# A change to a kernel

A Trainium2 kernel in Tile. Each change is traced through the code before it is run; then its result is given, and at the end why.

## The inputs

From the reference program:

~~~python
D_MODEL = 1024
BATCH = 1
SEQ = 256
DEPTH = 2
CHUNK = 64
N_A_LAYERS = DEPTH // 2
N_B_LAYERS = DEPTH - N_A_LAYERS
GMLP_BLOCK = 128
GMLP_WIDTH = D_MODEL
GMLP_GROUPS = 8
GMLP_GROUP_DIM = GMLP_WIDTH // GMLP_GROUPS
N_HEADS = 16
HEAD_DIM = D_MODEL // N_HEADS
LEFT_CHUNKS = 8
BAND = (LEFT_CHUNKS + 1) * CHUNK
PAD = LEFT_CHUNKS * CHUNK
REL_CLIP = 128
REL_SIZE = 2 * REL_CLIP + 1
D_FF = ((8 * D_MODEL // 3 + 127) // 128) * 128
CONV_WIDTH = 3
EPS = 1e-6
NEG_INF = -1e30
PLE_DIM = 256
SB_HEADS = 8
SB_HEAD_DIM = 64
SB_WIDTH = SB_HEADS * SB_HEAD_DIM
RW_HEADS = 8
RW_HEAD_DIM = 64
RW_WIDTH = RW_HEADS * RW_HEAD_DIM
RW_DECAY_LORA = 64
RW_AAA_LORA = 64
RW_GATE_LORA = 160
RW_GN_EPS = 64e-5
RW_IN = 3 * RW_WIDTH + RW_DECAY_LORA + RW_AAA_LORA + RW_GATE_LORA
HYB_IN = 3 * SB_WIDTH + RW_IN
HYB_OUT = SB_WIDTH + RW_WIDTH
MLA_HEADS = 16
MLA_NOPE = 64
MLA_ROPE = 32
MLA_V = 64
MLA_Q_RANK = 384
MLA_KV_RANK = 256
MLA_DOWN = MLA_Q_RANK + MLA_KV_RANK + MLA_ROPE
def setup_inputs(seed=0):
    out = dict(first_inputs(seed))
    for name, value in second_inputs(seed + 1).items():
        if name != "x":
            out[name + "_2"] = value
    return out
def setup_inputs(seed=0):
    import zlib
    import numpy as np
    out = dict(_drawn_inputs(seed))
    spreads = {}
    factors = {'a_v_norm_g': 5.007,
     'a_b_s': 7.592,
     'kv_norm_g': 8.0,
     'b_norm_g': 8.0,
     'f_conv_b': 5.26,
     'ffn_conv_b_2': 8.0,
     'ple_gate_norm_2': 5.866,
     'rw_a0_2': 4.227,
     'rw_k_k_2': 2.999,
     'rw_ln_w_2': 3.168,
     'rw_ln_b_2': 8.0,
     'mla_q_norm_2': 8.0,
     'mla_kv_norm_2': 5.198}
    for name, (base, spread) in spreads.items():
        noise = np.random.default_rng([zlib.crc32(name.encode()), seed]).standard_normal(out[name].shape)
        drawn = base * np.exp(spread * noise) if base else spread * noise
        out[name] = __import__('jax').numpy.asarray(drawn.astype(out[name].dtype))
    for name, factor in factors.items():
        out[name] = (out[name] * factor).astype(out[name].dtype)
    return out
~~~

## The kernel

This version passes the check below. Parts that the changes do not touch are left out, as marked.

~~~python
import math
from collections import deque
from contextlib import ExitStack, contextmanager
import numpy as np
import concourse.bass as bass
import concourse.tile as tile
from concourse import mybir
F32 = mybir.dt.float32
F32R = mybir.dt.float32r
I32 = mybir.dt.int32
AF = mybir.ActivationFunctionType
ALU = mybir.AluOpType
AX = mybir.AxisListType
PSUM = bass.MemoryType.PSUM
P = 128
S = 256
D = 1024
KD = D // P
FF = 2816
KF = FF // P
CT = 8
LOOK = 2
NEG = -1e30
EPS = 1e-6
# ... lines 25 to 45 left out
NVEC = _n
def _shape_consts():
# ... lines 48 to 77 left out
    cols = np.zeros((P, 8), f)
    cols[:, 0] = inv[i % 16]
    for e, (c0, s0) in enumerate(((64, 96), (32, 0))):
        ph, a, one = np.zeros(P), np.zeros(P), np.ones(P)
# ... lines 82 to 84 left out
        one[c0:c0 + 32] = 0.0
        one[s0:s0 + 32] = 0.0
        cols[:, 1 + 3 * e], cols[:, 2 + 3 * e], cols[:, 3 + 3 * e] = ph, a, one
    c["rope"] = cols
    return c
CONSTS = _shape_consts()
CGROUP = {
    "c0": ["ident", "ones", "hones"],
    "c1": ["sbmask", "anti", "bones", "sel", "reset", "gmask", "amask", "eye64", "lev4", "lev5"],
# ... lines 94 to 107 stand in the diff
        self.nchunks = nchunks
        self.spec = []
        self.chunks = {}
        self.n = 0
        pool = lambda name, bufs, **k: ctx.enter_context(tc.tile_pool(name=name, bufs=bufs, **k))
        self.cp = pool("cp", 1)
        self.hp = pool("hp", 1)
        self.raw = pool("raw", 4)
# ... lines 116 to 121 stand in the diff
        self.pst = pool("pst", 2, space=PSUM)
        self.pso = pool("pso", 1, space=PSUM)
        self.turn = 0
        self.cst = {}
        self.drp = pool("drp", 1, space=bass.MemoryType.DRAM)
# ... lines 127 to 129 left out
    def t(self, pool, shape, tag, dt=F32, **k):
        return pool.tile(shape, dt, tag=tag, name=self.uid(tag), **k)
    def pg(self, shape=(P, 512)):
        return self.t(self.psg, list(shape), "g")
    def ps(self, shape):
        return self.t(self.pss, list(shape), "s")
    def pt(self, shape):
        return self.t(self.pst, list(shape), "t")
    def po(self, shape):
        return self.t(self.pso, list(shape), "o")
    def pa(self, shape=(P, 512)):
        self.turn ^= 1
        return (self.ps if self.turn else self.pt)(shape)
    def mm(self, out, lhsT, rhs, start=True, stop=True):
        self.nc.tensor.matmul(out, lhsT=lhsT, rhs=rhs, start=start, stop=stop, skip_group_check=True)
    def load_consts(self, pool, group):
# ... lines 146 to 149 left out
        for n in CGROUP[group]:
            k = CONSTS[n].shape[1]
            self.cst[n] = ct[:, o:o + k]
            o += k
    def col(self, name, idx=(0,), j=0):
        o = VOFF[name, idx] + j
        return self.vec[:, o:o + 1]
    def cols(self, name, idx=(0,), n=KD):
        o = VOFF[name, idx]
        return self.vec[:, o:o + n]
    def _chunk(self, c):
        if c in self.chunks or c >= self.nchunks:
            return
        nc = self.nc
        raw = self.t(self.raw, [P, CT * P], "raw")
# ... lines 165 to 171 stand in the diff
            nc.vector.tensor_tensor(lo[:, sl], raw[:, sl], hi[:, sl].bitcast(F32), ALU.subtract)
        self.chunks[c] = (hi, lo)
    def w(self, name, idx, k0, cols, n=1):
        i = len(self.spec)
        c, o = divmod(i, CT)
        assert o + n <= CT
        for k in range(c, c + 1 + LOOK):
            self._chunk(k)
        for k in range(n):
            self.spec.append((name, idx, k0, cols(k) if callable(cols) else cols))
        hi, lo = self.chunks[c]
        return hi[:, o * P:(o + n) * P], lo[:, o * P:(o + n) * P]
    def gemm_tile(self, X, ps, name, idx, cols, first=True, k0=0):
        n = len(X)
        for k, (xh, xl) in enumerate(X):
            wh, wl = self.w(name, idx, k0 + k * P, cols)
            self.mm(ps, wh, xh, start=first and k == 0, stop=False)
            self.mm(ps, wh, xl, start=False, stop=False)
            self.mm(ps, wl, xh, start=False, stop=k == n - 1)
    def gemm_rows(self, X, ps2, name, idx, c0, ks=None):
        n = len(X)
        for k in range(*(ks or (0, n))):
            xh, xl = X[k]
            wh, wl = self.w(name, idx, k * P, lambda j: ((c0 + j * P, P),), 4)
            for t in range(2):
                ts = slice(t * P, t * P + P)
                self.mm(ps2[t], xh[:, ts], wh, start=k == 0, stop=False)
# ... lines 199 to 220 stand in the diff
        self.nc.scalar.activation(xh, src, AF.Copy)
        self.nc.vector.tensor_tensor(xl, src, xh.bitcast(F32), ALU.subtract)
        return xh, xl
    def newton(self, x, n, out=None):
        v, sp = self.nc.vector, self.sp
        i = self.t(sp, [P, n], f"nwi{n}", I32)
        j = self.t(sp, [P, n], f"nwj{n}", I32)
        v.tensor_scalar(i, x.bitcast(I32), 1, None, ALU.logical_shift_right)
        v.tensor_scalar(j, i, -1.0, MAGIC, ALU.mult, ALU.add)
        y = j.bitcast(F32)
        a = self.t(sp, [P, n], f"nwa{n}")
        b = self.t(sp, [P, n], f"nwb{n}")
        ys = [self.t(sp, [P, n], f"nwy{n}_{k}") for k in range(3)]
        if out is not None:
            ys[2] = out
        for k in range(3):
            v.scalar_tensor_tensor(a, y, -0.5, y, ALU.mult, ALU.mult)
            v.tensor_tensor(b, a, x, ALU.mult)
            v.scalar_tensor_tensor(ys[k], b, 1.5, y, ALU.add, ALU.mult)
# ... lines 240 to 262 stand in the diff
        dg = self.t(sp, [P, 2, P], "dg")
        for t in range(2):
            nc.vector.tensor_scalar(dg[:, t], self.cst["ident"], rT[:, t:t + 1], None, ALU.mult)
        ps = self.pa([P, S])
        self.mm(ps, self.cst["ones"], dg.rearrange("p a b -> p (a b)"))
        rb = self.t(sp, [P, S], "rb", bufs=4)
        nc.scalar.copy(rb, ps)
        return rb
    def add_h(self, i, ps):
        self.nc.vector.tensor_tensor(self.h[i], ps, self.h[i], ALU.add)
    def proj_residual(self, X, name, idx):
        for i in range(KD):
            ps = self.pg([P, S])
            self.gemm_tile(X, ps, name, idx, ((i * P, P),))
# ... lines 277 to 299 stand in the diff
                ps2 = [self.pg() for _ in range(2)]
                self.gemm_rows(X, ps2, "a_w_in", (0,), D + hf * 512)
                for t in range(2):
                    o = vt[t][:, hf * 512:hf * 512 + 512]
                    a.activation(o, ps2[t], AF.Gelu_apprx_tanh, scale=rT[:, t:t + 1])
                    sq = self.t(p, [P, 512], "vsq")
                    a.activation(sq, o, AF.Square, accum_out=ss[:, hf, t:t + 1])
            x = self.t(p, [P, 2], "vms")
            x2 = self.t(p, [P, 2], "vms2")
            v.tensor_tensor(x, ss[:, 0], ss[:, 1], ALU.add)
            v.tensor_scalar(x2, x, 1.0 / D, EPS, ALU.mult, ALU.add)
            rv = self.newton(x2, 2)
# ... lines 312 to 316 left out
            def gate(g):
                ps = self.pa([P, 2, P])
                for n in range(2):
                    self.mm(ps[:, n], vt[n][:, g * P:g * P + P], ws[:, g])
                s1 = self.t(p, [P, 2, P], "gs1")
                for n in range(2):
                    v.scalar_tensor_tensor(s1[:, n], ps[:, n], self.col("a_v_norm_g", (0,), g), bs[:, g], ALU.mult, ALU.add)
                s2 = self.t(p, [P, S], "gs2")
                v.tensor_tensor(s2, s1.rearrange("p a b -> p (a b)"), us[g], ALU.mult)
                G.append(self.split_plain(s2))
            us = []
            for i in range(KD):
                ps = self.pg([P, S])
                self.gemm_tile(X, ps, "a_w_in", (0,), ((i * P, P),))
                u0 = self.t(p, [P, S], "u0")
                v.tensor_tensor(u0, ps, rb, ALU.mult)
                u = self.t(p, [P, S], "u", bufs=8)
                a.activation(u, u0, AF.Gelu_apprx_tanh)
                us.append(u)
                if i >= 4:
                    gate(2 * (i - 4))
                    gate(2 * (i - 4) + 1)
            self.proj_residual(G, "a_w_out", (0,))
# ... lines 340 to 355 stand in the diff
                ps = self.pg([P, S])
                self.gemm_tile(Xk, ps, "w_kv", (), ((i * P, P),))
                k = self.t(p, [P, S], "k", bufs=3)
                v.tensor_tensor(k, ps, rb, ALU.mult)
                ps = self.pg([P, S])
                self.gemm_tile(Xq, ps, "b_w_q", (0,), ((i * P, P),))
                q = self.t(p, [P, S], "q", bufs=3)
                v.scalar_tensor_tensor(q, ps, 0.125, rb, ALU.mult, ALU.mult)
# ... lines 364 to 368 left out
                W = [self.softmax_head(p, q[r], k[r], bias[:, 2 * (i % 2) + e])
                     for e, r in enumerate((slice(0, 64), slice(64, 128)))]
                self.pv_heads(p, W, [[x[:, i * P + 64 * e:i * P + 64 * e + 64] for x in vv] for e in range(2)],
                              O, (0, 1, 2), "wt", 4)
            self.proj_residual(O, "b_w_o", (0,))
    def softmax_head(self, p, q, k, bias):
        nc = self.nc
        v, a = nc.vector, nc.scalar
        ps = self.ps([P, 384])
# ... lines 378 to 383 left out
        parts = (slice(0, 128), slice(128, 384))
        for i, c in enumerate(parts):
            v.tensor_tensor_reduce(s[:, c], ps[:, c], bias[:, c], -1.0, 3e38, ALU.add, ALU.min, m[:, i:i + 1])
        for i, c in enumerate(parts):
            a.activation(e[:, c], s[:, c], AF.Exp, bias=m[:, i:i + 1], scale=-1.0, accum_out=l[:, i:i + 1])
        rl = self.t(p, [P, 2], "rl", bufs=4)
        v.reciprocal(rl, l)
        pn = self.t(p, [P, 384], "pn", bufs=4)
# ... lines 392 to 398 stand in the diff
            pt = self.pt([P, 384])
            for b, s in enumerate(order):
                nc.tensor.transpose(pt[:, b * P:b * P + P], w[:, s * P:s * P + P], self.cst["ident"])
            wt = self.t(p, [P, 384], tag, bufs=bufs)
            nc.scalar.copy(wt, pt)
            wts.append(wt)
        po = self.po([P, S])
        for b in range(2):
            for e in range(2):
                r = slice(64 * e, 64 * e + 64)
                if b == 0:
# ... lines 410 to 422 stand in the diff
            H = []
            for i in range(KF):
                ps = self.pg([P, 2, S])
                for j in range(2):
                    self.gemm_tile(X, ps[:, j], "f_w_in", (l,), (((j * KF + i) * P, P),), first=j == 0)
                pad = pads[i % 3]
                v.tensor_tensor(pad[:, :, 2:], ps, rb.unsqueeze(1).to_broadcast([P, 2, S]), ALU.mult)
                cc = []
                for j in range(2):
                    cw = lambda k: self.col("f_conv_w", (l, k), j * KF + i)
                    c0 = self.t(p, [P, S], "c0", bufs=3)
                    a.activation(c0, pad[:, j, 2:], AF.Identity, bias=self.col("f_conv_b", (l,), j * KF + i), scale=cw(2))
                    c1 = self.t(p, [P, S], "c1", bufs=3)
                    v.scalar_tensor_tensor(c1, pad[:, j, 1:S + 1], cw(1), c0, ALU.mult, ALU.add)
                    c2 = self.t(p, [P, S], "c2", bufs=4)
                    v.scalar_tensor_tensor(c2, pad[:, j, 0:S], cw(0), c1, ALU.mult, ALU.add)
                    cc.append(c2)
                sg = self.t(p, [P, S], "sg")
                a.activation(sg, cc[1], AF.Silu)
                H.append(self.hidden(p, sg, cc[0]))
            self.proj_residual(H, "f_w_down", (l,))
    def hidden(self, p, x, y):
        pr = self.t(p, [P, S], "pr", bufs=3)
        self.nc.vector.tensor_tensor(pr, x, y, ALU.mult)
        hh = self.t(p, [P, S], "hh", F32R, bufs=KF)
        hl = self.t(p, [P, S], "hl", F32R, bufs=KF)
# ... lines 449 to 473 stand in the diff
            H = []
            for i in range(KF):
                ps = self.pg([P, 2, S])
                for j in range(2):
                    self.gemm_tile(X, ps[:, j], "ffn_w_in_2", (l,), (((j * KF + i) * P, P),), first=j == 0)
                pad = pads[i % 3]
                v.tensor_tensor(pad[:, :, 2:], ps, rb.unsqueeze(1).to_broadcast([P, 2, S]), ALU.mult)
                cw = lambda k: self.col("ffn_conv_w_2", (l, k), i)
                c0 = self.t(p, [P, S], "c0", bufs=3)
                a.activation(c0, pad[:, 1, 2:], AF.Identity, bias=self.col("ffn_conv_b_2", (l,), i), scale=cw(2))
                c1 = self.t(p, [P, S], "c1", bufs=3)
                v.scalar_tensor_tensor(c1, pad[:, 1, 1:S + 1], cw(1), c0, ALU.mult, ALU.add)
                c2 = self.t(p, [P, S], "c2", bufs=3)
                v.scalar_tensor_tensor(c2, pad[:, 1, 0:S], cw(0), c1, ALU.mult, ALU.add)
# ... lines 488 to 498 stand in the diff
        for i in range(KD):
            ps = self.pg([P, S])
            self.gemm_tile(X, ps, "ple_w_proj_2", (l,), ((i * P, P),))
            e = self.t(p, [P, S], "ple_e", bufs=KD)
            a.copy(e, ps)
            E.append(e)
        rT, rb = self.stats(E, D)
        rh = self.t(p, [P, S], "ple_rh")
        v.tensor_scalar(rh, rb, 0.5, None, ALU.mult)
        for i in range(KD):
            v.scalar_tensor_tensor(E[i], E[i], self.col("ple_norm_2", (l,), i), rh, ALU.mult, ALU.mult)
        return E
# ... lines 511 to 518 stand in the diff
            z = self.t(p, [P, S], "ple_z")
            v.tensor_tensor(z, ps, rb, ALU.mult)
            th = self.t(p, [P, S], "ple_t")
            a.activation(th, z, AF.Tanh, scale=0.5)
# ... lines 523 to 535 stand in the diff
        one = lambda name, *sh: self.t(p, list(sh), name, bufs=1)
        c64 = lambda x: x.rearrange("p (c t) -> p c t", t=64)
        half = lambda e: slice(64 * e, 64 * e + 64)
        lora, g2a = b2(512), b2(512)
        g2b = self.t(p, [32, 512], "b2", bufs=NB2)
        for x, n in ((lora, "lora"), (g2a, "g2a"), (g2b, "g2b")):
            a.dma_start(out=x, in_=d[n])
        hw0, ha0, hka, omk = (one(n, P, 4) for n in ("hw0", "ha0", "hka", "omk"))
        v.tensor_scalar(hw0, self.cols("rw_w0_2", n=4), 0.5, None, ALU.mult)
# ... lines 545 to 553 stand in the diff
            g.memset(x[:, 129:130], 1.0)
        E = one("E", P, 4, 4, 65)
        g.memset(E[:, :, :, 0:1], 1.0)
# ... lines 557 to 559 left out
        for i, x in enumerate((dY, dZ)):
# ... lines 561 to 563 left out
        SV = one("SV", P, 4, 4, 2, 64)
        RW0 = 1536
# ... lines 566 to 594 stand in the diff
            v.tensor_scalar(s, s, 0.5, 0.5, ALU.mult, ALU.add)
            R["gl"][i] = s
        def lora_(j):
            js = slice(j * P, j * P + P)
            ps = self.pa([P, S])
            self.mm(ps, lora[0:64, js], R["tw"])
            th = tm()
            a.activation(th, ps, AF.Tanh, scale=0.5, bias=hw0[:, j:j + 1])
            lw = tm()
            v.tensor_scalar(lw, th, -0.5 * CDEC, -0.5 * CDEC, ALU.mult, ALU.add)
            L = tm()
            v.tensor_tensor_scan(L, cst["reset"], lw, 0.0, ALU.mult, ALU.add)
            a.activation(E[:, j, :, 1:65], c64(L), AF.Exp)
            en = f1()
            a.activation(en, L, AF.Exp, scale=-1.0)
            R["ENL"][j] = en
            ps = self.pa([P, S])
            self.mm(ps, lora[64:128, js], R["wal"][64:128])
            ta = f1()
            a.activation(ta, ps, AF.Tanh, scale=0.5, bias=ha0[:, j:j + 1])
            R["TA"][j] = ta
        def kn(j):
            if j == 0:
                R["psn"] = self.po([P, 2, 8])
            sq = tm()
# ... lines 620 to 622 left out
        def knf():
# ... lines 624 to 626 left out
        def prep(j):
# ... lines 628 to 647 left out
        def gp(j):
# ... lines 649 to 651 left out
            for e in range(2):
                ps = self.pa([P, 4, P])
# ... lines 654 to 657 left out
                r2 = half(1 - e)
                v.tensor_tensor(gb[r2], ps[r2, :, 0:64], gm(0)[r2], ALU.mult)
                R["GR"][j, e] = gr
            R["GB"][j] = gb
        bc8 = lambda m: cst[m].unsqueeze(1).to_broadcast([P, 8, 64])
        def am(q):
            ps = self.pa([P, 8, 64])
# ... lines 665 to 671 left out
                (nc.sync, a)[e].dma_start(out=dA[:, e, 8 * q:8 * q + 8], in_=na[half(e)])
            R["MA"][q] = b2(8, 64)
# ... lines 674 to 680 stand in the diff
                (nc.sync, a)[tb % 2].dma_start(out=IA[tb * 32:tb * 32 + 32], in_=blk(dA, tb))
            tf = tp.rearrange("p t s -> p (t s)")
            for t in range(1, 16):
                x = tf[:, 0:t * t].rearrange("p (c s) -> p c s", c=t)
                v.tensor_tensor(x, IA[:, t, 0:t].unsqueeze(1).to_broadcast([P, t, t]),
                                T[:, 0:t, 0:t].rearrange("p s c -> p c s"), ALU.mult)
                v.tensor_reduce(T[:, t, 0:t], x, AX.X, ALU.add)
            v.tensor_copy(TT, T.rearrange("p t s -> p s t"))
            for tb in range(4):
                nc.sync.dma_start(out=blk(dY, tb), in_=T[tb * 32:tb * 32 + 32])
                a.dma_start(out=blk(dZ, tb), in_=TT[tb * 32:tb * 32 + 32])
# ... lines 692 to 696 left out
        def pairs(lhs, rhs):
            ps = self.pa([P, 8, 64])
# ... lines 699 to 705 left out
            v.tensor_tensor(R["W"][q], ps, bc8(f"lev{l}"), ALU.mult)
# ... lines 707 to 715 left out
        def val(j):
# ... lines 717 to 739 left out
        def bv(q):
# ... lines 741 to 748 left out
        def bt(e, i):
# ... lines 750 to 776 left out
        def cs_(c):
# ... lines 778 to 781 left out
            s1 = tm(P, 4, 64)
# ... lines 783 to 801 left out
        def gn(j):
            y = R["y"][j // 2][:, j % 2]
            ps = self.pa([P, S])
            self.mm(ps, cst["bones"], y)
            yc = f1()
            v.scalar_tensor_tensor(yc, ps, -1.0 / 64, y, ALU.mult, ALU.add)
            R["YC"][j] = yc
        def gv(j):
            if j == 0:
                R["psv"] = self.po([P, 2, 8])
            sq = tm()
            a.activation(sq, R["YC"][j], AF.Square)
            for t in range(2):
                self.mm(R["psv"][:, t, 2 * j:2 * j + 2], sq[:, t * P:t * P + P], cst["hones"])
        def gvf():
            x = self.t(p, [P, 16], "kn")
            v.tensor_scalar(x, R["psv"].rearrange("p a b -> p (a b)"), 1.0 / 64, 64e-5, ALU.mult, ALU.add)
            R["rv"] = self.rows(p, self.newton(x, 16))
        def ob(j):
            ps = self.pa([P, S])
            self.mm(ps, cst["sel"][0:8, j * P:j * P + P], R["rv"])
            yn = tm()
            v.tensor_tensor(yn, ps, R["YC"][j], ALU.mult)
            y2 = tm()
# ... lines 826 to 832 stand in the diff
            q = f1()
            v.scalar_tensor_tensor(q, ps, 0.125, rb, ALU.mult, ALU.mult)
            R["qa"][j] = q
        def kv(o, k):
            if k == 0:
                R["ps2"] = [self.pg() for _ in range(2)]
                self.align(4)
            self.gemm_rows(X, R["ps2"], "hyb_w_in_2", (0,), 512 + 512 * o, (k, k + 1))
            if k == KD - 1:
                R["kv"][o] = []
                for t in range(2):
                    x = b2(512)
                    a.activation(x, R["ps2"][t], AF.Copy, scale=rT[:, t:t + 1])
                    R["kv"][o].append(x)
        def jk(j):
            ps = self.pa([P, S])
            for t in range(2):
                self.mm(ps[:, (1 - t) * P:(2 - t) * P], R["kv"][0][t][:, j * P:j * P + P], cst["anti"])
            x = f1()
# ... lines 852 to 859 left out
        def sz(j, e):
            ps = self.ps([P, 384])
            self.mm(ps[:, 0:128], R["qa"][j][half(e), 0:P], R["kr"][j][half(e), P:S])
            self.mm(ps[:, 128:384], R["qa"][j][half(e), P:S], R["kr"][j][half(e)])
            th = st()
            a.activation(th, ps, AF.Tanh, scale=0.5)
            sg = st()
            v.scalar_tensor_tensor(sg, th, 1.0, cst["sbmask"], ALU.add, ALU.mult)
            b = st()
            v.tensor_scalar(b, sg, -1.0, 1.0, ALU.mult, ALU.add)
# ... lines 870 to 872 left out
            w = st()
            v.tensor_tensor(w[:, 0:128], sg[:, 0:128], ex[:, 0:128], ALU.mult)
            v.tensor_tensor(w[:, 128:384], sg[:, 128:384], ex[:, 129:385], ALU.mult)
            R["ST"][j, e] = w
        OA = []
# ... lines 878 to 884 stand in the diff
                name, *args = step.split(".")
                env[name](*(int(x) for x in args))
        self.proj_residual(OA + [R["OB"][j] for j in range(4)], "hyb_w_out_2", (0,))
    def rows(self, p, r):
        ps = self.pa([8, S])
        for t in range(2):
            self.nc.tensor.transpose(ps[:, t * P:t * P + P], r[:, t * 8:t * 8 + 8], self.cst["ident"])
        o = self.t(p, [8, S], "rows", bufs=1)
        self.nc.scalar.copy(o, ps)
        return o
# ... lines 895 to 901 stand in the diff
        pi = self.t(p, [P, S], "pos", I32, bufs=1)
        a.dma_start(out=pi, in_=d["pos"].partition_broadcast(P))
        pf = self.t(p, [P, S], "posf", bufs=1)
        v.tensor_copy(pf, pi)
        rc = cst["rope"]
# ... lines 907 to 918 left out
        for ci, cc in enumerate((C1, C2, C3)):
            r1 = self.t(p, [P, S], f"red{ci}", bufs=1)
            v.scalar_tensor_tensor(r1, kf2, -cc, r0, ALU.mult, ALU.add)
            r0 = r1
        tabs = []
        for e in range(2):
            x = self.t(p, [P, S], "rx0")
            v.tensor_scalar(x, r0, rc[:, 1 + 3 * e:2 + 3 * e], None, ALU.add)
            for cmp, sg in ((ALU.is_gt, -1.0), (ALU.is_lt, 1.0)):
# ... lines 928 to 930 left out
                v.tensor_tensor(x2, x, m, ALU.add)
# ... lines 932 to 934 left out
            s = self.t(p, [P, S], "rx3")
            a.activation(s, y, AF.Sin)
# ... lines 937 to 958 stand in the diff
        self.mm(psk, cst["kmap"][0:64], km)
        krot = self.t(p, [P, S], "krot", bufs=1)
        a.copy(krot, psk)
        tq = []
        for e in range(2):
            t = self.t(p, [P, S], f"tq{e}", bufs=1)
            v.scalar_tensor_tensor(t, tabs[e], 1.0 / math.sqrt(96.0), rqb, ALU.mult, ALU.mult)
            tq.append(t)
        vv = [self.t(p, [P, D], "vv") for _ in range(2)]
        self.align(4)
        for hf in range(2):
            ps2 = [self.pg() for _ in range(2)]
            n = len(Xkv)
            for k, (xh, xl) in enumerate(Xkv):
                wh, wl = self.w("mla_w_ukv_2", (0,), k * P,
                                lambda j: tuple(((8 * hf + 2 * j + u) * P + 64, 64) for u in range(2)), 4)
                for t in range(2):
                    ts = slice(t * P, t * P + P)
                    self.mm(ps2[t], xh[:, ts], wh, start=k == 0, stop=False)
                    self.mm(ps2[t], xl[:, ts], wh, start=False, stop=False)
# ... lines 979 to 981 left out
        O = []
        for i in range(KD):
# ... lines 984 to 986 left out
            for e in range(2):
                r = slice(64 * e, 64 * e + 64)
                r2 = slice(64 - 64 * e, 128 - 64 * e)
# ... lines 990 to 993 left out
            W = []
            for e in range(2):
# ... lines 996 to 1002 left out
                W.append(self.softmax_head(p, q, kh[e], cst["causal"]))
            self.pv_heads(p, W, [[x[:, i * P + 64 * e:i * P + 64 * e + 64] for x in vv] for e in range(2)],
                          O, (0, 1, 2), "wt", 4)
        self.proj_residual(O, "mla_w_o_2", (0,))
    def finish(self):
        nc = self.nc
        with self.phase("finish", 1) as p:
            rT, rb = self.stats(self.h, D)
            for i in range(KD):
                o = self.t(p, [P, S], "out", bufs=4)
                nc.vector.scalar_tensor_tensor(o, self.h[i], self.col("final_norm_2", (), i), rb, ALU.mult, ALU.mult)
                nc.sync.dma_start(out=self.d["out"][i], in_=o)
    def run(self, stages=("gmlp", "f0", "att", "f1", "hyb", "g0", "mla", "g1")):
        self.begin()
        if "gmlp" in stages:
            self.gmlp()
        if "f0" in stages:
            self.ffn1(0)
        if "att" in stages:
            self.attention_block1()
# ... lines 1023 to 1041 stand in the diff
        else:
            self.finish()
def pack_weights(inputs, spec, nchunks):
    wall = np.zeros((nchunks, P, CT, P), np.float32)
    for i, (name, idx, k0, pieces) in enumerate(spec):
        if name is None:
# ... lines 1048 to 1051 left out
        c, o = divmod(i, CT)
        at = 0
        for c0, n in pieces:
# ... lines 1055 to 1057 left out
    return wall.reshape(nchunks, P, CT * P)
def pack_inputs(inputs):
# ... lines 1060 to 1062 left out
    vec = np.zeros((P, NVEC), f)
# ... lines 1064 to 1078 left out
    of = inputs["b_rel_bias"][0][:, np.clip(q + P - k, -128, 128) + 128]
# ... lines 1080 to 1088 left out
def build(nc, inputs, stages=None, nchunks=NCH):
# ... lines 1090 to 1095 left out
    with tile.TileContext(nc) as tc:
        with ExitStack() as ctx:
            net = Net(ctx, tc, d, nchunks)
# ... lines 1099 to 1111 left out
~~~

## The check

Each version is built for the chip and then run in the instruction-level simulator with its race detector on. The run must end, and the outputs must be finite and agree with the reference within bounds. A version can fail by a data race, a semaphore race, a deadlock, NaN or inf, wrong values, a read of memory that it has not written, or a refusal by the build. The simulator fills memory that was never written with NaN and refuses most reads of bytes that still belong to an earlier tile. Tile gives a tile its slot at its first write; tiles of one tag take their slots in the order in which the code first writes them, while other ready work may be reordered; a deadlock over slots is found when the kernel is built.

## Change 1, to the kernel above

~~~diff
--- before.py
+++ after.py
@@ -94,14 +94,36 @@
     "c2": ["causal", "kmap", "rope"],
 }
 HYB_ORDER = """
-kx.0 kx.1 kx.2 kx.3 wal kn.0 kn.1 kn.2 kn.3 rx.0 lora_.0 rx.1 lora_.1 rx.2 knf lora_.2 rx.3 lora_.3
-prep.0 vx.0 prep.1 qa.0 vx.1 prep.2 qa.1 vx.2 prep.3 gp.0 qa.2 gp.1 am.0 qa.3 gp.2 vx.3 gp.3 am.1 inv16
-kv.0.0 val.0 kv.0.1 val.1 kv.0.2 val.2 kv.0.3 val.3 kv.0.4 bv.0 kv.0.5 bv.1 kv.0.6 kv.0.7 bt.0.0 bt.1.0 gl.0 bt.0.1 bt.1.1 gl.1 jk.0 jk.1 jk.2 jk.3
+kx.0 kx.1 wal kn.0 kn.1 kn.2 kn.3 rx.0 lora_.0 lora_.1 knf hu rx.1 lora_.2 lora_.3
+prep.0 prep.1 vx.0 qa.0 prep.2 qa.1 prep.3 gp.0 qa.2 gp.1 am.0 qa.3 gp.2 vx.1 gp.3 am.1 inv16
+kv.0.0 val.0 kv.0.1 val.1 kv.0.2 val.2 kv.0.3 val.3 kv.0.4 bv.0 kv.0.5 bv.1 kv.0.6 kv.0.7 bt.0.0 bt.1.0 gl bt.0.1 bt.1.1 jk.0 jk.1 jk.2 jk.3
 kv.1.0 sz.0.0 kv.1.1 sz.0.1 kv.1.2 kv.1.3 gt.0 kv.1.4 gt.1 kv.1.5 gt.2 kv.1.6 gt.3 kv.1.7 jv.0 jv.1
 sz.1.0 lw_.4.0 sz.1.1 lw_.4.1 ly.0 ly.1 lz.0 lz.1 sp.0 lw_.5.0 sp.1 lw_.5.1 sz.2.0 lz.0 lz.1
 ck.0 sz.2.1 ct.0 cs_.0 cy.0 ck.1 sz.3.0 ct.1 cs_.1 sp.2 cy.1 ck.2 sz.3.1 ct.2 cs_.2 cy.2 ck.3 sp.3 ct.3 cy.3
 gn.0 gn.1 gn.2 gn.3 gv.0 gv.1 gv.2 gv.3 gvf ob.0 ob.1 ob.2 ob.3
 """
+class Sums:
+    def __init__(self, net, tag="sqa"):
+        self.net, self.tag, self.acc = net, tag, None
+    def add(self, h, scale=1.0):
+        net = self.net
+        sq = net.t(net.sp, [P, S], self.tag if self.acc is None else "sq")
+        net.nc.scalar.activation(sq, h, AF.Square, scale=scale)
+        if self.acc is not None:
+            a2 = net.t(net.sp, [P, S], self.tag)
+            net.nc.vector.tensor_tensor(a2, self.acc, sq, ALU.add)
+            sq = a2
+        self.acc = sq
+    def total(self, ps):
+        for t in range(2):
+            self.net.mm(ps[:, t:t + 1], self.acc[:, t * P:t * P + P], self.net.cst["ones"][:, 0:1])
+    def mean(self, dim):
+        net = self.net
+        ps = net.pa([P, 2])
+        self.total(ps)
+        x = net.t(net.sp, [P, 2], "msq")
+        net.nc.vector.tensor_scalar(x, ps, 1.0 / dim, EPS, ALU.mult, ALU.add)
+        return x
 class Net:
     def __init__(self, ctx, tc, d, nchunks):
         self.ctx, self.tc, self.nc, self.d = ctx, tc, tc.nc, d
@@ -116,6 +138,7 @@
         self.whp = pool("whp", 3)
         self.wlp = pool("wlp", 3)
         self.sp = pool("sp", 2)
+        self.xp = pool("xp", KD)
         self.side = 0
         self.psg = pool("psg", 3, space=PSUM)
         self.pss = pool("pss", 2, space=PSUM)
@@ -165,7 +188,7 @@
         nc.sync.dma_start(out=raw, in_=self.d["wall"][c])
         hi = self.t(self.whp, [P, CT * P], "whi", F32R)
         lo = self.t(self.wlp, [P, CT * P], "wlo", F32R)
-        q = 512
+        q = CT * P
         for s in range(CT * P // q):
             sl = slice(s * q, s * q + q)
             nc.scalar.activation(hi[:, sl], raw[:, sl], AF.Copy)
@@ -199,22 +222,27 @@
                 self.mm(ps2[t], xl[:, ts], wh, start=False, stop=False)
                 self.mm(ps2[t], xh[:, ts], wl, start=False, stop=k == n - 1)
     @contextmanager
-    def phase(self, name, xbufs):
+    def phase(self, name, xbufs=1):
         self.side ^= 1
         with self.tc.tile_pool(name=name, bufs=2, side="right" if self.side else "left", reuse_waits="tile") as p:
             self.p, self.xbufs = p, xbufs
             yield p
-    def xtile(self):
-        return (self.t(self.p, [P, S], "xh", F32R, bufs=self.xbufs),
-                self.t(self.p, [P, S], "xl", F32R, bufs=self.xbufs))
-    def split(self, tiles, gains):
-        nc, X = self.nc, []
-        for i, h in enumerate(tiles):
-            xh, xl = self.xtile()
-            nc.scalar.activation(xh, h, AF.Copy, scale=gains[:, i:i + 1])
-            nc.vector.scalar_tensor_tensor(xl, h, gains[:, i:i + 1], xh.bitcast(F32), ALU.mult, ALU.subtract)
-            X.append((xh, xl))
-        return X
+    def xtile(self, own=True):
+        if own:
+            return [self.t(self.p, [P, S], n, F32R, bufs=self.xbufs) for n in ("xh", "xl")]
+        return [self.t(self.xp, [P, S], n, F32R) for n in ("xh", "xl")]
+    def split(self, h, gain, own=True):
+        xh, xl = self.xtile(own)
+        self.nc.scalar.activation(xh, h, AF.Copy, scale=gain)
+        self.nc.vector.scalar_tensor_tensor(xl, h, gain, xh.bitcast(F32), ALU.mult, ALU.subtract)
+        return xh, xl
+    def enter(self, gains):
+        sums, X = Sums(self), []
+        for i, h in enumerate(self.h):
+            X.append(self.split(h, gains[:, i:i + 1], False))
+            sums.add(h)
+        rT = self.newton(sums.mean(D), 2)
+        return X, rT, self.bcast(rT)
     def split_plain(self, src, xh=None, xl=None):
         if xh is None:
             xh, xl = self.xtile()
@@ -240,23 +268,10 @@
             y = ys[k]
         return y
     def stats(self, tiles, dim):
-        nc, sp = self.nc, self.sp
-        acc = None
+        sums = Sums(self)
         for h in tiles:
-            sq = self.t(sp, [P, S], "sq", bufs=3)
-            nc.scalar.activation(sq, h, AF.Square)
-            if acc is None:
-                acc = sq
-            else:
-                a2 = self.t(sp, [P, S], "sqa")
-                nc.vector.tensor_tensor(a2, acc, sq, ALU.add)
-                acc = a2
-        ps = self.pa([P, 2])
-        for t in range(2):
-            self.mm(ps[:, t:t + 1], acc[:, t * P:t * P + P], self.cst["ones"][:, 0:1])
-        x = self.t(sp, [P, 2], "msq")
-        nc.vector.tensor_scalar(x, ps, 1.0 / dim, EPS, ALU.mult, ALU.add)
-        rT = self.newton(x, 2)
+            sums.add(h)
+        rT = self.newton(sums.mean(dim), 2)
         return rT, self.bcast(rT)
     def bcast(self, rT):
         nc, sp = self.nc, self.sp
@@ -277,23 +292,23 @@
             self.add_h(i, ps)
     def begin(self):
         nc, d = self.nc, self.d
+        self._chunk(0)
+        self.vec = self.t(self.cp, [P, NVEC], "vec")
+        nc.scalar.dma_start(out=self.vec, in_=d["vec"])
         self.h = [self.t(self.hp, [P, S], f"h{i}") for i in range(KD)]
         for i in range(KD):
-            nc.scalar.dma_start(out=self.h[i], in_=d["x"][i])
-        self.vec = self.t(self.cp, [P, NVEC], "vec")
-        nc.scalar.dma_start(out=self.vec, in_=d["vec"])
+            (nc.scalar, nc.sync)[i % 2].dma_start(out=self.h[i], in_=d["x"][i])
         self.load_consts(self.cp, "c0")
     def gmlp(self):
         nc, d = self.nc, self.d
         v, a = nc.vector, nc.scalar
-        with self.phase("gmlp", 16) as p:
+        X, rT, rb = self.enter(self.cols("a_norm_g"))
+        with self.phase("gmlp", 8) as p:
             ws = self.t(p, [P, 8, P], "ws", bufs=1)
             a.dma_start(out=ws, in_=d["ws"])
             bs = self.t(p, [P, 8, P], "bs", bufs=1)
             a.dma_start(out=bs, in_=d["bs"].partition_broadcast(P))
             v.memset(ws[64:128, :, 0:64], 0.0)
-            X = self.split(self.h, self.cols("a_norm_g"))
-            rT, rb = self.stats(self.h, D)
             vt = [self.t(p, [P, D], "vt") for _ in range(2)]
             ss = self.t(p, [P, 2, 2], "ss")
             for hf in range(2):
@@ -340,16 +355,16 @@
     def attention_block1(self):
         nc, d = self.nc, self.d
         v, a = nc.vector, nc.scalar
-        with self.phase("att1", 24) as p:
-            Xk = self.split(self.h, self.cols("kv_norm_g", ()))
-            rT, rb = self.stats(self.h, D)
+        Xk, rT, rb = self.enter(self.cols("kv_norm_g", ()))
+        with self.phase("att1", 16) as p:
             vv = [self.t(p, [P, D], "vv") for _ in range(2)]
             for hf in range(2):
                 ps2 = [self.pg() for _ in range(2)]
                 self.gemm_rows(Xk, ps2, "w_kv", (), D + hf * 512)
                 for t in range(2):
                     a.activation(vv[t][:, hf * 512:hf * 512 + 512], ps2[t], AF.Copy, scale=rT[:, t:t + 1])
-            Xq = self.split(self.h, self.cols("b_norm_g"))
+            bg = self.cols("b_norm_g")
+            Xq = [self.split(h, bg[:, i:i + 1]) for i, h in enumerate(self.h)]
             O = []
             bias = None
             for i in range(KD):
@@ -392,7 +407,7 @@
         v.tensor_scalar(pn[:, 0:128], e[:, 0:128], rl[:, 0:1], None, ALU.mult)
         a.activation(pn[:, 128:384], e[:, 128:384], AF.Copy, scale=rl[:, 1:2])
         return pn
-    def pv_heads(self, p, W, vh, O, order, tag, bufs):
+    def pv_heads(self, p, W, vh, O, order, tag, bufs, out=(None, None)):
         nc = self.nc
         wts = []
         for w in W:
@@ -410,13 +425,12 @@
                     self.mm(po[r], vh[e][0], wts[e][:, 0:256], stop=False)
                 else:
                     self.mm(po[r, P:S], vh[e][1], wts[e][:, 256:384], start=False)
-        O.append(self.split_plain(po))
+        O.append(self.split_plain(po, *out))
     def ffn1(self, l):
         nc = self.nc
         v, a = nc.vector, nc.scalar
-        with self.phase(f"ffn1_{l}", 8) as p:
-            X = self.split(self.h, self.cols("f_norm_g", (l,)))
-            rT, rb = self.stats(self.h, D)
+        X, rT, rb = self.enter(self.cols("f_norm_g", (l,)))
+        with self.phase(f"ffn1_{l}") as p:
             pads = [self.t(p, [P, 2, S + 2], f"pad{i}", bufs=1) for i in range(3)]
             for t in pads:
                 nc.gpsimd.memset(t[:, :, 0:2], 0.0)
@@ -449,25 +463,35 @@
         return self.split_plain(pr, hh, hl)
     def between(self):
         nc = self.nc
-        v = nc.vector
-        g = self.t(self.sp, [P, KD], "gg", bufs=1)
-        v.tensor_tensor(g, self.cols("final_norm_g", ()), self.cols("attn_norm_2", (0,)), ALU.mult)
-        X = self.split(self.h, g)
-        r1, rb1 = self.stats(self.h, D)
-        for i in range(KD):
-            v.scalar_tensor_tensor(self.h[i], self.h[i], self.col("final_norm_g", (), i), rb1, ALU.mult, ALU.mult)
-        r2, rb2 = self.stats(self.h, D)
-        r = self.t(self.sp, [P, 2], "r12")
-        rb = self.t(self.sp, [P, S], "rb", bufs=4)
-        v.tensor_tensor(r, r1, r2, ALU.mult)
-        v.tensor_tensor(rb, rb1, rb2, ALU.mult)
-        return X, r, rb
+        v, sp = nc.vector, self.sp
+        gf = self.cols("final_norm_g", ())
+        g = self.t(sp, [P, KD], "gg", bufs=1)
+        v.tensor_tensor(g, gf, self.cols("attn_norm_2", (0,)), ALU.mult)
+        s1, s2, X = Sums(self), Sums(self, "sqb"), []
+        for i, h in enumerate(self.h):
+            X.append(self.split(h, g[:, i:i + 1], False))
+            s1.add(h)
+            s2.add(h, gf[:, i:i + 1])
+        ps = self.pa([P, 4])
+        s1.total(ps[:, 0:2])
+        s2.total(ps[:, 2:4])
+        x = self.t(sp, [P, 4], "msq4", bufs=1)
+        y = self.t(sp, [P, 2], "msq")
+        v.tensor_scalar(x[:, 0:2], ps[:, 0:2], 1.0 / D, EPS, ALU.mult, ALU.add)
+        v.tensor_scalar(y, x[:, 0:2], EPS, None, ALU.mult)
+        v.scalar_tensor_tensor(x[:, 2:4], ps[:, 2:4], 1.0 / D, y, ALU.mult, ALU.add)
+        r = self.newton(x, 4)
+        rb = self.bcast(r[:, 2:4])
+        rb1 = self.bcast(r[:, 0:2])
+        def update():
+            for i in range(KD):
+                v.scalar_tensor_tensor(self.h[i], self.h[i], gf[:, i:i + 1], rb1, ALU.mult, ALU.mult)
+        return X, r[:, 2:4], rb, update
     def ffn2(self, l):
         nc = self.nc
         v, a = nc.vector, nc.scalar
-        with self.phase(f"ffn2_{l}", 8) as p:
-            X = self.split(self.h, self.cols("ffn_norm_2", (l,)))
-            rT, rb = self.stats(self.h, D)
+        X, rT, rb = self.enter(self.cols("ffn_norm_2", (l,)))
+        with self.phase(f"ffn2_{l}", 2) as p:
             pads = [self.t(p, [P, 2, S + 2], f"pad{i}", bufs=1) for i in range(3)]
             for t in pads:
                 nc.gpsimd.memset(t[:, 1, 0:2], 0.0)
@@ -488,11 +512,13 @@
                 ge = self.t(p, [P, S], "sg")
                 a.activation(ge, c2, AF.Gelu)
                 H.append(self.hidden(p, ge, pad[:, 0, 2:]))
+            E = self.ple_e(l, p)
             self.proj_residual(H, "ffn_w_out_2", (l,))
+            self.ple(l, E, p)
     def ple_e(self, l, p):
         nc = self.nc
         v, a = nc.vector, nc.scalar
-        pt = self.t(p, [P, 2, S], "ple_p")
+        pt = self.t(p, [P, 2, S], "ple_p", bufs=1)
         nc.gpsimd.dma_start(out=pt, in_=self.d["p"][l])
         X = [self.split_plain(pt[:, k]) for k in range(2)]
         E = []
@@ -511,8 +537,7 @@
     def ple(self, l, E, p):
         nc = self.nc
         v, a = nc.vector, nc.scalar
-        X = self.split(self.h, self.cols("ple_gate_norm_2", (l,)))
-        rT, rb = self.stats(self.h, D)
+        X, rT, rb = self.enter(self.cols("ple_gate_norm_2", (l,)))
         for i in range(KD):
             ps = self.pg([P, S])
             self.gemm_tile(X, ps, "ple_w_gate_2", (l,), ((i * P, P),))
@@ -523,13 +548,18 @@
             ge = self.t(p, [P, S], "ple_g")
             v.scalar_tensor_tensor(ge, th, 1.0, E[i], ALU.add, ALU.mult)
             v.tensor_tensor(self.h[i], self.h[i], ge, ALU.add)
-    def hybrid(self, p):
+    def hybrid(self):
         nc, d, cst = self.nc, self.d, self.cst
         v, a, g = nc.vector, nc.scalar, nc.gpsimd
-        X, rT, rb = self.between()
+        X, rT, rb, hu = self.between()
+        with self.phase("hyb") as p:
+            self.hybrid_body(p, X, rT, rb, hu)
+    def hybrid_body(self, p, X, rT, rb, hu):
+        nc, d, cst = self.nc, self.d, self.cst
+        v, a, g = nc.vector, nc.scalar, nc.gpsimd
         self.load_consts(p, "c1")
-        NTM, NST, NB2 = 8, 5, 18
-        f1 = lambda: self.t(p, [P, S], "f1", bufs=20)
+        NTM, NST, NB2 = 10, 5, 18
+        f1 = lambda dt=F32: self.t(p, [P, S], "f1", dt, bufs=20)
         tm = lambda *sh: self.t(p, list(sh) or [P, S], "tm", bufs=NTM)
         b2 = lambda *sh: self.t(p, [P, *sh], "b2", bufs=NB2)
         st = lambda: self.t(p, [P, 384], "st", bufs=NST)
@@ -545,9 +575,9 @@
         v.tensor_scalar(ha0, self.cols("rw_a0_2", n=4), 0.5, None, ALU.mult)
         v.tensor_scalar(hka, self.cols("rw_k_a_2", n=4), 0.5, None, ALU.mult)
         v.tensor_scalar(omk, hka, -1.0, 1.0, ALU.mult, ALU.add)
-        pads = [one(f"rpad{i}", P, S + 1) for i in range(3)]
+        pads = [one(f"rpad{i}", P, 2, S + 1) for i in range(2)]
         for t in pads:
-            g.memset(t[:, 0:1], 0.0)
+            g.memset(t[:, :, 0:1], 0.0)
         EX = [one(f"EX{i}", P, 386) for i in range(2)]
         for x in EX:
             g.memset(x[:, 0:1], 1.0)
@@ -566,29 +596,38 @@
         R = dict(kx={}, rx={}, vx={}, gl={}, qa={}, kv={}, kr={}, vr={}, ENL={}, TA={}, KP={}, KR={}, BK={}, GR={}, GB={},
                  MA={}, Y={}, Y2={}, Z={}, W={}, GT={}, BL={}, BV={}, BT={}, ST={}, YC={}, OB={})
         cnt = [0]
-        def mixed(muj, *pieces):
-            ps = self.pg([P, S])
-            self.gemm_tile(X, ps, "hyb_w_in_2", (0,), pieces)
-            pad = pads[cnt[0] % 3]
+        def mixed(*parts):
+            n = len(parts)
+            ps = self.pg([P, n, S])
+            for i, (muj, pieces) in enumerate(parts):
+                self.gemm_tile(X, ps[:, i], "hyb_w_in_2", (0,), pieces, first=i == 0)
+            pad = pads[cnt[0] % 2]
             cnt[0] += 1
-            v.tensor_tensor(pad[:, 1:], ps, rb, ALU.mult)
-            df = tm()
-            v.tensor_tensor(df, pad[:, 0:S], pad[:, 1:], ALU.subtract)
-            xm = f1()
-            v.scalar_tensor_tensor(xm, df, self.col("rw_mu_2", (0,), muj), pad[:, 1:], ALU.mult, ALU.add)
-            return xm
-        def kx(j):
-            R["kx"][j] = mixed(4 + j, (RW0 + 512 + j * P, P))
-        def rx(j):
-            R["rx"][j] = mixed(j, (RW0 + j * P, P))
-        def vx(j):
-            R["vx"][j] = mixed(8 + j, (RW0 + 1024 + j * P, P))
+            v.tensor_tensor(pad[:, 0:n, 1:], ps, rb.unsqueeze(1).to_broadcast([P, n, S]), ALU.mult)
+            out = []
+            for i, (muj, pieces) in enumerate(parts):
+                df = tm()
+                v.tensor_tensor(df, pad[:, i, 0:S], pad[:, i, 1:], ALU.subtract)
+                xm = f1()
+                v.scalar_tensor_tensor(xm, df, self.col("rw_mu_2", (0,), muj), pad[:, i, 1:], ALU.mult, ALU.add)
+                out.append(xm)
+            return out
+        def cols_(o, j):
+            return (4 * o + j, ((RW0 + 512 * o + j * P, P),))
+        def rx(q):
+            R["rx"][2 * q], R["rx"][2 * q + 1] = mixed(cols_(0, 2 * q), cols_(0, 2 * q + 1))
+        def kx(q):
+            R["kx"][2 * q], R["kx"][2 * q + 1] = mixed(cols_(1, 2 * q), cols_(1, 2 * q + 1))
+        def vx(q):
+            R["vx"][2 * q], R["vx"][2 * q + 1] = mixed(cols_(2, 2 * q), cols_(2, 2 * q + 1))
         def wal():
-            R["wal"] = mixed(12, (RW0 + 1536, P))
+            R["wal"], x = mixed((12, ((RW0 + 1536, P),)), (13, ((RW0 + 1664, P),)))
             R["tw"] = tm(64, S)
             a.activation(R["tw"], R["wal"][0:64], AF.Tanh)
-        def gl(i):
-            x = mixed(13 + i, *(((RW0 + 1792, 32), (-1, 96)) if i else ((RW0 + 1664, P),)))
+            gates(0, x)
+        def gl():
+            gates(1, *mixed((14, ((RW0 + 1792, 32), (-1, 96)))))
+        def gates(i, x):
             n = 32 if i else P
             s = one(f"sg{i}", n, S)
             a.activation(s, x[0:n], AF.Tanh, scale=0.5)
@@ -674,7 +713,7 @@
             g.tensor_tensor(R["MA"][q], na, bc8("eye64"), ALU.add)
         def inv16():
             blk = lambda x, tb: x[tb * 16:tb * 16 + 16, :, :, tb * 16:tb * 16 + 16].rearrange("t e j s -> (e j) t s")
-            IA, T, TT, tp = (one(n, P, 16, 16) for n in ("IA", "T16", "TT16", "tp16"))
+            IA, T, TT, tp = (tm(P, 16, 16) for _ in range(4))
             g.memset(T, 0.0)
             g.memset(T.rearrange("p t s -> p (t s)")[:, 0:256:17], 1.0)
             for tb in range(4):
@@ -826,7 +865,7 @@
             v.scalar_tensor_tensor(y2, yn, self.col("rw_ln_w_2", (0,), j), R["BL"][j], ALU.mult, ALU.add)
             o = tm()
             v.tensor_tensor(o, y2, R["GT"][j], ALU.mult)
-            R["OB"][j] = self.split_plain(o)
+            R["OB"][j] = self.split_plain(o, f1(F32R), f1(F32R))
         def qa(j):
             ps = self.pg([P, S])
             self.gemm_tile(X, ps, "hyb_w_in_2", (0,), ((j * P, P),))
@@ -878,7 +917,7 @@
         def sp(j):
             self.pv_heads(p, [R["ST"][j, e] for e in range(2)],
                           [[R["vr"][t][:, j * P + 64 * e:j * P + 64 * e + 64] for t in (1, 0)] for e in range(2)],
-                          OA, (0, 2, 1), "st", NST)
+                          OA, (0, 2, 1), "st", NST, (f1(F32R), f1(F32R)))
         env = dict(locals())
         with self.tc.manual_schedule(engines={mybir.EngineType.PE}):
             for step in HYB_ORDER.split():
@@ -895,7 +934,11 @@
     def align(self, n):
         while len(self.spec) % n:
             self.w(None, None, 0, ())
-    def mla(self, p):
+    def mla(self):
+        X, rT, rb = self.enter(self.cols("attn_norm_2", (1,)))
+        with self.phase("mla", 13) as p:
+            self.mla_body(p, X, rb)
+    def mla_body(self, p, X, rb):
         nc, d, cst = self.nc, self.d, self.cst
         v, a, g = nc.vector, nc.scalar, nc.gpsimd
         self.load_consts(p, "c2")
@@ -937,22 +980,24 @@
             t = self.t(p, [P, S], f"tab{e}", bufs=1)
             v.tensor_scalar(t, s, rc[:, 2 + 3 * e:3 + 3 * e], rc[:, 3 + 3 * e:4 + 3 * e], ALU.mult, ALU.add)
             tabs.append(t)
-        X = self.split(self.h, self.cols("attn_norm_2", (1,)))
-        rT, rb = self.stats(self.h, D)
         swap = lambda c: ((c + 16, 16), (c, 16))
-        def down(pieces, tag):
-            ps = self.pg([P, S])
-            self.gemm_tile(X, ps, "mla_w_down_2", (0,), pieces)
-            c = self.t(p, [P, S], tag, bufs=1)
-            v.tensor_tensor(c, ps, rb, ALU.mult)
-            return c
-        ckv = [down(((384 + j * P, P),), f"ckv{j}") for j in range(2)]
-        cq = [down(((j * P, P),), f"cq{j}") for j in range(3)]
-        kro = down(swap(640) + ((640, 32), (-1, 64)), "kro")
-        Xkv = self.split(ckv, self.cols("mla_kv_norm_2", n=2))
-        rkT, rkb = self.stats(ckv, 256)
-        Xq = self.split(cq, self.cols("mla_q_norm_2", n=3))
-        rqT, rqb = self.stats(cq, 384)
+        def down(tag, *parts):
+            ps = self.pg([P, 2, S])
+            for i, pieces in enumerate(parts):
+                self.gemm_tile(X, ps[:, i], "mla_w_down_2", (0,), pieces, first=i == 0)
+            c = self.t(p, [P, 2, S], tag, bufs=1)
+            v.tensor_tensor(c, ps, rb.unsqueeze(1).to_broadcast([P, 2, S]), ALU.mult)
+            return c[:, 0], c[:, 1]
+        def latent(c, gain):
+            gs = self.cols(gain, n=len(c))
+            out = [self.split(x, gs[:, i:i + 1]) for i, x in enumerate(c)]
+            rT, rb = self.stats(c, P * len(c))
+            return out, rT, rb
+        ckv = down("ckv", *(((384 + j * P, P),) for j in range(2)))
+        cq = down("cq", *(((j * P, P),) for j in range(2)))
+        cq2, kro = down("ckr", ((2 * P, P),), swap(640) + ((640, 32), (-1, 64)))
+        Xkv, rkT, rkb = latent(ckv, "mla_kv_norm_2")
+        Xq, rqT, rqb = latent((*cq, cq2), "mla_q_norm_2")
         km = self.t(p, [64, S], "km", bufs=1)
         v.tensor_tensor(km, kro[0:64], tabs[1][0:64], ALU.mult)
         psk = self.pa([P, S])
@@ -1023,19 +1068,13 @@
         if "f1" in stages:
             self.ffn1(1)
         if "hyb" in stages:
-            with self.phase("hyb", 8) as p:
-                self.hybrid(p)
+            self.hybrid()
         if "g0" in stages:
             self.ffn2(0)
-            with self.phase("ple0", 10) as p:
-                self.ple(0, self.ple_e(0, p), p)
         if "mla" in stages:
-            with self.phase("mla", 16) as p:
-                self.mla(p)
+            self.mla()
         if "g1" in stages:
             self.ffn2(1)
-            with self.phase("ple1", 10) as p:
-                self.ple(1, self.ple_e(1, p), p)
         if "raw" in stages:
             for i in range(KD):
                 self.nc.sync.dma_start(out=self.d["out"][i], in_=self.h[i])
~~~

### Trace

1. The hunks in order.
- `HYB_ORDER`: kx/rx/vx run in pairs, `gl` runs once, `hu` is new, and lora_ 2 and 3 move.
- `Sums`: sp tags "sqa", "sqb", "sq", "msq".
- `xp`: KD slots for "xh" and "xl".
- `_chunk`: `q = CT * P`, one pass of 1024 columns.
- `phase`/`xtile`/`split`/`enter`: entry splits move to xp.
- `stats`: uses `Sums`.
- `begin`: chunk 0 first, then vec, then h over two queues.
- gmlp, attention, ffn1: enter before the phase; xbufs 8, 16 and 1.
- `pv_heads`: optional `out`.
- `between`: one four-column newton, plus a deferred update of h.
- ffn2: absorbs ple; xbufs 2.
- hybrid: NTM 10, two double pads, paired `mixed`, inv16 tiles in "tm", OA and OB in "f1".
- mla: paired `down`, xbufs 13.
- `run`: separate ple phases gone.

2. Do two "sqa" slots suffice? The first `add` writes sqa#0 as the square. The second writes "sq" and then sqa#1 = acc + sq. The third a2 takes the slot of #0, whose last reader was that sum. The eighth follows the same pattern. The next `Sums` waits for the two `total` matmuls, which depend on nothing later. In `between`, "sqa" and "sqb" are separate and share only "sq", each of which dies at its own add. No cycle arises.

3. Is xp too small? Each `enter` writes eight pairs into eight slots. The next `enter` must wait for the old X's matmuls. In ffn2, `self.ple(l, E, p)` enters after `proj_residual`, and ffn2's X was last read in the KF loop. Hybrid's X is last read at `kv.1.7`, ahead of g0. A call with `own=False` never touches `self.p`, so entering before the phase opens is safe.

4. Own slots. gmlp: G has eight pairs, xbufs 8. Attention: Xq 8 plus O 8 gives 16. mla: Xkv 2, Xq 3 and O 8 give 13. ffn2: `ple_e` splits two halves with xbufs 2, and `hidden` supplies hh and hl itself. Each count is met exactly. Hybrid has one slot, and its printed splits in `ob` and `sp` pass f1 tiles explicitly.

5. Is the algebra in `between` right? Formerly h' = h·gf·r1, and r = r1·r2 with r2 = 1/sqrt(r1²·m2 + EPS). That equals 1/sqrt(m2 + EPS/r1²) = 1/sqrt(m2 + EPS·(m1 + EPS)). The code sets `x[:, 0:2]` to m1 + EPS, y to EPS times it, and `x[:, 2:4]` to `ps/D + y`, where s2 squares with scale gf. The forms agree. All four columns of x are written before `newton(x, 4)`. Each `total` matmul starts and ends its own column, so clearing the bank's written-bits loses no partial sum.

6. When does h change? `update` writes h[i] at step `hu`, after the split and both squares read it; Tile orders the write behind those reads. The first later reader is `proj_residual` into h at the end of hybrid. `hu` is a parameter of `hybrid_body`, so `env = dict(locals())` holds it. rb and rb1 take two of four "rb" slots. r lives in nwy4_2, a tag that no other printed call uses.

7. Paired PSUM in `mixed` and `down`. `[P, 2, S]` is 2·256·4 = 2048 bytes, one bank. For i=0, k=0 start is true and clears the bits of the whole bank on all four quadrants. For i=1, `first=i == 0` makes start false, so the first write finds clear bits and overwrites, then accumulates. The Trainium skill's PSUM page gives exactly this idiom for groups with disjoint columns: `first_mm` only on the first matmul in the bank. The groups run one after the other, so no second start intervenes.

8. Indices. `cols_(1, 0)` gives mu index 4 and column RW0+512, as kx.0 had; `cols_(2, 3)` gives 11 and RW0+1408, as vx.3 had. wal gives 12 at 1536 and 13 at 1664; gl gives 14 with 32+96 columns. In mla, kro's pieces sum to 16+16+32+64 = 128. `latent` uses 256 and 384. All agree with the removed lines.

9. Pads. The memset covers `t[:, :, 0:1]` of both halves. The product fills `[:, 0:n, 1:]`, and df reads columns 0 to 255 of the same half i < n, so no unwritten column is read. When a pad returns two calls later, its readers are tracked.

10. Weight stream. Each gemm takes 8 tiles and `ple_e` takes 8·2 = 16, so `align(4)` adds nothing and the total stays. The spec is recorded in trace order. `_chunk(0)` in `begin` is guarded by `c in self.chunks`.

11. Do names exist when the order uses them? lora_.0 follows wal; rx.1 gives rx 2 and 3 before prep.2; vx.1 gives 2 and 3 after gp.2, formerly after vx.2. The body of gp is left out, so whether gp.2 reads vx is unseen. Its printed lines use gm and write GR and GB only.

12. "tm" in inv16: `tm(P, 16, 16)` is 1024 bytes, like the others. Four of ten slots are held, leaving six. tw's last reader is lora_.3. inv16 waits on am's output, not on val or later, so later users of tm wait for it without a cycle. IA is filled by four DMAs of 32 partitions, and T by the memset before it is read.

13. "f1" is the tight tag, with 20 slots. Before prep.0: kx 4, rx 4, ENL 4, TA 4, hence 16, plus wal until lora_.3 has read it. Afterwards vx arrives no earlier in total than before. Late: OA takes 8, YC 4 and OB 8, so 20 if all were held at once. OB[3] is written after YC 0 to 3 have been read, so the true figure is lower. If BL and GT also sit in f1, at gn.3 there are 8+4+4+4 = 20, and each ob then frees three against two taken. The lines allocating BL, GT and the prep outputs are left out, so this cannot be completed. No printed line exceeds 20.

14. Space in hybrid. Private xh/xl lose 16384, inv16 loses 4096, tm gains 2048 and pads gain 1028. Outside, xp gains 16384, "sq" loses 1024, sqb gains 2048 and small tiles gain a few hundred. The net is about +0.5 KiB. The total is unseen. ffn2 grows by the ple tiles, roughly 22 KiB, but its own printed tiles stay near 90 KiB.

15. Weighing. No printed line gives a wrong index, an unwritten read or a slot cycle. The riskiest new access is OA/OB in the shared f1 slots, closed as far as printed by `R["OB"][j] = self.split_plain(o, f1(F32R), f1(F32R))`, which writes after YC[j] is consumed. What remains is a slot deadlock there, or a space refusal in hybrid. The forecast is a pass.

Verdict before the run: it passes the check (chance of passing: 84 in 100).

### Result

The version passed the check.

## Why change 1 passed

A near version deadlocked:

~~~text
DeadlockException: Deadlock detected!
Tile sq1594_7728 (needed by I-7729, InstActivation from kernel.py::111) is waiting for a slot of tag 'sq' of pool 'sp' (bufs=2); all of that tag's slots are held by sq1590_7720, sq1591_7722.
Tile whi1713_8158 (needed by I-8160, InstActivation from kernel.py::194) is waiting for a slot of tag 'whi' of pool 'whp' (bufs=3); all of that tag's slots are held by whi1692_8036, whi1695_8066, whi1710_8128.
Tile raw1788_8427 (needed by I-8428, InstDMACopy from kernel.py::188) is waiting for a slot of tag 'raw' of pool 'raw' (bufs=4); all of that tag's slots are held by raw1712_8156, raw1744_8259, raw1747_8289, raw1785_8397.
[cut]
~~~

From that version to this one:

~~~diff
--- before.py
+++ after.py
@@ -108,5 +108,5 @@
     def add(self, h, scale=1.0):
         net = self.net
-        sq = net.t(net.sp, [P, S], "sq")
+        sq = net.t(net.sp, [P, S], self.tag if self.acc is None else "sq")
         net.nc.scalar.activation(sq, h, AF.Square, scale=scale)
         if self.acc is not None:
~~~

The change could most easily have broken in `between`, the one place where two `Sums` run interleaved: `s1.add(h)`, then `s2.add(h, gf[:, i:i + 1])`. The line that keeps it right is `self.tag if self.acc is None else "sq"`. The first squares go to "sqa" and "sqb"; each later square takes an "sq" slot only until its own `tensor_tensor` into `a2`.

The near version put every square in "sq", a tag of pool `sp` with 2 slots. For the first h, `s1` and `s2` each keep a square as `acc`, so both slots are held. The second `s1.add` needs a third slot. The accumulator of `s1` is released only by the sum that reads this third square, and that of `s2` only by a sum over a still later one, so the wait is circular. The message shows it: sq1594_7728 waits, with the slots held by sq1590_7720 and sq1591_7722. That these are the two first squares in `between` is likely; the message names the tag and an activation, not the call. A lone `Sums` is safe even there: one held square and one new one fit.

The waits on "whi" and "raw" are likely consequences, since the weight stream stalls behind the blocked work. The rule, a slot freed only after its tile's last reader, comes from Tile's slots and the message. The deadlock is found while building, so nothing reaches a chip.

The trace in hindsight. Step 2 decided it: "sqa" and "sqb" are separate and share only "sq", "each of which dies at its own add". Step 15 ranked f1 as the riskiest access instead, so the real risk was closed but not named as the main one.

Step 10 is false: "Each gemm takes 8 tiles". The down projections over H take KF = 22 each, 8·22 = 176 for one FFN, still a multiple of 4.

Step 13 is false: "vx arrives no earlier in total than before". Ahead of qa.0 two vx tiles now exist, formerly one.

Steps 11, 13 and 14 rested partly on left-out lines: gp's body, the allocation of BL and GT, the space total. The pass settles those slot and space doubts for the build.

To carry over. When running sums are interleaved in one tag, count the accumulators held at once plus the new tile against `bufs`; where they do not fit, a first tile kept as accumulator needs a slot outside the tag that the next term must use, or the tag needs more slots.
